# A change to a kernel

A Trainium2 kernel in raw Bass. Each change is traced through the code before it is run; then its result is given, and at the end why.

## The inputs

From the reference program:

~~~python
D_MODEL = 1024
BATCH = 1
SEQ = 256
DEPTH = 2
HEAD_DIM = 64
MOBA_HEADS = D_MODEL // (2 * HEAD_DIM)
NSA_HEADS = D_MODEL // (2 * HEAD_DIM)
NSA_KV_GROUPS = 2
NSA_HPG = NSA_HEADS // NSA_KV_GROUPS
MOBA_BLOCK = 256
MOBA_TOPK = 3
CMP_LEN = 32
CMP_STRIDE = 16
SLC_BLOCK = 64
SLC_TOPN = 16
WINDOW = 512
Q_CHUNK = 128
RMS_EPS = 1e-6
NEG = -1e9
FORCE_BONUS = 1e4
MOBA_W = MOBA_HEADS * HEAD_DIM
NSA_W = NSA_HEADS * HEAD_DIM
KV_W = NSA_KV_GROUPS * HEAD_DIM
SPLITS = [MOBA_W] * 4 + [NSA_W] + [KV_W] * 6 + [3 * NSA_HEADS] + [NSA_W]
D_IN = sum(SPLITS)
GRID_W = 64
NA_HEADS = 16
NA_HEAD_DIM = D_MODEL // NA_HEADS
NA_WIN_H = 8
NA_WIN_W = 16
MLA_HEADS = 16
MLA_Q_LORA = D_MODEL // 4
MLA_KV_LORA = D_MODEL // 8
MLA_NOPE = 64
MLA_ROPE = 32
MLA_V = 64
ROPE_THETA = 10000.0
Q_BLOCK = 128
FFN_DIM = 2816
N_EXPERTS = 8
TOP_K = 2
EXPERT_DIM = 1792
NORM_EPS = 1e-6
_drawn_inputs = setup_inputs
def setup_inputs(seed=0):
    out = dict(first_inputs(seed))
    for name, value in second_inputs(seed + 1).items():
        if name != "x":
            out[name + "_2"] = value
    return out
def setup_inputs(seed=0):
    import zlib
    import numpy as np
    out = dict(_drawn_inputs(seed))
    spreads = {}
    factors = {'pe_k': 8.0,
     'na_rpb_2': 8.0,
     'mla_q_norm_2': 8.0,
     'mla_kv_norm_2': 8.0,
     'final_norm_2': 5.639}
    for name, (base, spread) in spreads.items():
        noise = np.random.default_rng([zlib.crc32(name.encode()), seed]).standard_normal(out[name].shape)
        drawn = base * np.exp(spread * noise) if base else spread * noise
        out[name] = __import__('jax').numpy.asarray(drawn.astype(out[name].dtype))
    for name, factor in factors.items():
        out[name] = (out[name] * factor).astype(out[name].dtype)
    return out
~~~

## The kernel

This version passes the check below. Parts that the changes do not touch are left out, as marked.

~~~python
from contextlib import ExitStack
import numpy as np
import concourse.bass as bass
from concourse import mybir
F32 = mybir.dt.float32
F32R = mybir.dt.float32r
ALU = mybir.AluOpType
ACT = mybir.ActivationFunctionType
AX_X = mybir.AxisListType.X
P = 128
D = 1024
S = 256
MT = S // P
KT = D // P
HD = 64
STEP = 2048
RAW = 8
# ... lines 18 to 30 left out
PHASES = ["pre", "lay0", "lay1", "na", "ffn", "mla", "rt", "go"] + EXPERTS + ["more", "end"]
# ... lines 32 to 62 left out
def ada_steps(j):
    return [("ada", j, 0), ("ada", j, 1)]
def layer_steps(gates):
    place = [(6, 0, 0), (7, 0, 1), (8, 1, 0), (8, 1, 1), (9, 2, 0), (10, 2, 1), (10, 3, 0), (11, 3, 1),
             (12, 4, 0), (13, 4, 1), (13, 5, 0), (14, 5, 1)]
# ... lines 68 to 73 stand in the diff
    return out
def na_steps():
    halves = dict(zip(range(2, 14), (x for j in range(6) for x in ada_steps(j))))
# ... lines 77 to 82 left out
def ffn_steps():
    out, n = [], 0
    for s in range(FFN_SLOTS):
        out += [("w", n), ("w", n + 1)]
        n += 2
        if s >= 1:
            out += ada_steps(s - 1) + [("w", n)]
            n += 1
    return out + [("w", n)]
def mla_steps():
# ... lines 93 to 99 stand in the diff
    "ffn": ffn_steps(),
    "mla": mla_steps(),
}
STEPS.update({p: [("w", i) for i in range(3 * MOE_SLOTS)] for p in EXPERTS + ["more"]})
STEPS = {p: STEPS.get(p, []) for p in PHASES}
SPLITS = {p: sum(x[0] == "w" for x in STEPS[p]) for p in PHASES}
PARTS = {p: [x[1] for x in STEPS[p] if x[0] == "ada" and x[2] == 0] for p in PHASES}
# ... lines 107 to 137 left out
        for _ in range(reps):
# ... lines 139 to 151 left out
def raw_released(p, i):
    if STEPS[p][i][0] == "w":
        return "split_used", STEPS[p][i][1]
    return "raw_used", i
# ... lines 156 to 172 stand in the diff
    "bank7": {"lay": 1, "na": 1, "mla": 1},
    "brow": {"pre": 1, "lay": 1, "na": 1, "ffn": 2},
# ... lines 175 to 189 left out
    "consts": {"pre": 2},
    "counted": {"go": 1},
    "cout": {"lay": 2},
    "cout_used": {"lay": 2},
# ... lines 194 to 204 stand in the diff
    "g_tanh": {"lay": 1},
    "gg": {"lay": 1},
# ... lines 207 to 211 left out
    "hi": {"lay": 20, "na": 16, "ffn": 33, "mla": 9, "moe": 21, "more": 21},
    "k_sum": {"mla": 2},
# ... lines 214 to 220 stand in the diff
    "mean_x": {"lay0": 2, "lay1": 3, "na": 3, "ffn": 3, "mla": 3},
    "o_used": {"lay": 6, "na": 4, "mla": 4},
    "out_half": {"ffn": 1},
    "out_m0": {"lay": 1, "na": 1, "ffn": 1, "mla": 1},
    "over": {"go": 1},
    "par_in": {"pre": 1},
    "probs": {"lay": 48, "na": 32, "mla": 32},
    "probs_t": {"lay": 24, "na": 16, "mla": 16},
    "pt": {"lay": 24, "na": 16, "mla": 16},
# ... lines 230 to 236 stand in the diff
    "router": {"mla": 1, "rt": 1},
# ... lines 238 to 289 left out
class Signals:
    def __init__(self, nc, ctx):
        self.nc, self.ctx, self.sems, self.made = nc, ctx, {}, {}
    def sem(self, name):
        if name not in self.sems:
            self.sems[name] = self.ctx.enter_context(self.nc.semaphore(name))
        return self.sems[name]
# ... lines 297 to 308 left out
        self.sg = signals
        self.phase, self.rep = "pre", 0
        self.own, self.kept = {}, {}
    def enter(self, phase, rep=0):
        self.phase, self.rep = phase, rep
        self.own = self.kept[phase] = {}
    def resume(self, phase):
        self.phase, self.rep, self.own = phase, 0, self.kept[phase]
    def at(self, name, k, unit=1):
        v = self.sg.value(name, self.phase, self.rep, k)
        assert not isinstance(v, int) or v > 0, (name, self.phase, k, v)
        return self.sg.sem(name), v * unit
    def inc(self, name, unit=1):
        d = self.sg.made.setdefault(name, {})
        if not (isinstance(self.rep, int) and self.rep):
            d[self.phase] = d.get(self.phase, 0) + 1
        self.own[name] = self.own.get(name, 0) + 1
        return self.sg.sem(name), unit
    def last(self, name):
        return self.at(name, self.own[name])
def build(nc, dram):
    ctx = ExitStack()
    with ctx:
        at = [nc.sbuf_base + (-nc.sbuf_base) % 64]
# ... lines 333 to 339 left out
        raw = sb("raw", [P, RAW, STEP])
# ... lines 341 to 343 left out
        hh = sb("h_hi", [P, KT, S], F32R)
        hl = sb("h_lo", [P, KT, S], F32R)
# ... lines 346 to 348 left out
        acc = sb("acc", [P, 2, 512])
        brow = sb("brow", [1, D])
        par = sb("par", [P, dram["par"].shape[1]])
        cs = sb("cs", [P, 2, KT])
        modc = sb("modc", [P, 3, 16])
        ab = sb("ab", [P, 2, KT])
# ... lines 355 to 399 left out
        xn_l = nc.alloc_sbuf_tensor_at("xn_l", [P, MT, D], F32, offset=y_at)
# ... lines 401 to 436 left out
        row_no, before, token = rc[:, 0:S], rc[:, S:S + P], rc[:, S + P:S + P + MT]
# ... lines 438 to 461 left out
        PS = ctx.enter_context(nc.psum_tensor("PS", [P, 8, 512], F32))
# ... lines 463 to 484 left out
        LPS = [{}, {}]
# ... lines 486 to 496 left out
        sg = Signals(nc, ctx)
        x_rows = nc.dram_tensor("x_rows", (S, D), F32).ap()
        y_rows = nc.dram_tensor("y_rows", (1 + ROUNDS, P, D), F32).ap()
        settled = sg.sem("settled")
# ... lines 501 to 551 left out
        LAY_BANK = (0, 1, 2, 5, 6, 7) + (0, 1, 2, 0, 1, 2, 0, 1, 2, 0)
# ... lines 553 to 562 left out
        def _(sp):
            e = Count(sg)
            def stream(phase, rep, base, stride):
                for i in range(len(STEPS[phase])):
                    if RAW_NEED[phase][i] is not None:
                        sp.wait_ge(*e.at(*RAW_NEED[phase][i]))
# ... lines 569 to 577 stand in the diff
            for p in PHASES[:PHASES.index("more")]:
                if p == "pre":
                    e.enter(p)
                    sp.dma_start(par[:], dram["par"]).then_inc(*e.inc("par_in", 16))
                if p == "moe0":
# ... lines 583 to 600 left out
        def _(pool):
# ... lines 602 to 609 left out
            def mean(a, b, n, name):
# ... lines 611 to 613 left out
                pool.sem_inc(settled)
            def rstd(sq_wait, spans, sums="sq", done="rstd", name="mean_sq"):
                pool.wait_ge(*e.at(sums, sq_wait))
                pool.sem_inc(settled)
# ... lines 618 to 620 left out
            def rstd_halves(col, other, sums, done, name):
                pool.wait_ge(*e.at(sums, 2))
                pool.sem_inc(settled)
                mean(col, col + 1, D, name)
                pool.wait_ge(*e.at(sums, 3))
                pool.sem_inc(settled)
# ... lines 627 to 630 left out
                pool.sem_inc(settled)
                g.tensor_tensor(st[:, s_rs + col:s_rs + col + 1], st[:, s_ms + other:s_ms + other + 1],
                                st[:, s_half:s_half + 1], ALU.pow).then_inc(*e.inc(done))
            for name, n in (("x", MT), ("y", 1), ("split_used", SPL)):
                for _ in range(n):
                    g.memset(spare[:], 0.0).then_inc(*e.inc(name))
                    pool.wait_ge(*e.at(name, e.own[name]))
# ... lines 638 to 650 left out
            pool.wait_ge(*e.at("xn", 2))
# ... lines 652 to 706 left out
        def _(pe):
            t = nc.tensor
            e = Count(sg)
            def mm3(out, lhs, rhs, start, stop):
                t.matmul(out, lhs[0], rhs[0], start=start, stop=False, skip_group_check=True)
                t.matmul(out, lhs[0], rhs[1], start=False, stop=False, skip_group_check=True)
                return t.matmul(out, lhs[1], rhs[0], start=False, stop=stop, skip_group_check=True)
            def arrived(n):
                pe.wait_ge(*e.at("raw_used", STEP_OF_SPLIT[e.phase][n] + 1))
                return wh[:, SPL_AT[e.phase][n], :], wls[RAW_AT[e.phase][STEP_OF_SPLIT[e.phase][n]]]
            def keep_warm(n, bank):
                for _ in range(n):
                    t.matmul(PS[:, bank, :], ident, par[:, 0:512], start=True, stop=True)
            used = {}
            def bank_free(b):
                if used.get(b, 0):
                    pe.wait_ge(*e.at(f"bank{b}", used.get(b, 0)))
                used[b] = used.get(b, 0) + 1
            def tok_pieces(n, banks, width, first=True, fresh=False):
                for kh in range(2):
                    w = arrived(n + kh)
                    for ks in ((0, 1), (2, 3)) if fresh else ((0, 1, 2, 3),):
                        if fresh:
                            pe.wait_ge(*e.at("h", 2 * kh + ks[-1] // 2 + 1))
                        for m in range(MT):
                            if kh == 0 and ks[0] == 0 and first:
                                bank_free(banks[m])
                            for k in ks:
                                kt = kh * 4 + k
                                lhs = [a[:, kt, m * P:(m + 1) * P] for a in (hh, hl)]
                                rhs = [a[:, k * width:(k + 1) * width] for a in w]
                                last = mm3(PS[:, banks[m], 0:width], lhs, rhs, kt == 0, kt == KT - 1)
                                if m == MT - 1 and k == 3:
                                    last.then_inc(*e.inc("split_used"))
                                if k % 2 == 1:
                                    yield
            def feat_pieces(n, banks, order=(0, 1, 2, 3), fresh=False):
                for kh in range(2):
                    w = arrived(n + kh)
                    for ks in ((0, 1), (2, 3)) if fresh else ((0, 1, 2, 3),):
                        if fresh:
                            pe.wait_ge(*e.at("h", 2 * kh + ks[-1] // 2 + 1))
                        for i, f in enumerate(order):
# ... lines 750 to 752 left out
                            for k in ks:
                                kt = kh * 4 + k
                                lhs = [a[:, k * 512 + f * P:k * 512 + (f + 1) * P] for a in w]
                                last = mm3(PS[:, b, (i % 2) * S:(i % 2 + 1) * S], lhs, (hh[:, kt, :], hl[:, kt, :]),
                                           kt == 0 and i % 2 == 0, kt == KT - 1)
                            if i == 3 and ks[-1] == 3:
                                last.then_inc(*e.inc("split_used"))
                            yield
            def tok_slot(n, banks, width, first=True, fresh=False):
                for _ in tok_pieces(n, banks, width, first, fresh):
                    pass
            def feat_slot(n, banks, order=(0, 1, 2, 3), fresh=False):
                for _ in feat_pieces(n, banks, order, fresh):
                    pass
# ... lines 767 to 773 stand in the diff
                                        start=True, stop=True)
                else:
                    if j % 6 == 4:
                        pe.wait_ge(*e.at("brow", 0 if e.phase == "mla" else j // 6 + (e.phase != "lay0"), 16))
# ... lines 778 to 783 stand in the diff
                    for k in range(2):
# ... lines 785 to 789 left out
                pe.wait_ge(*e.at("xn", 1))
# ... lines 791 to 793 left out
                pe.wait_ge(*e.at("xn", 2))
# ... lines 795 to 798 left out
            def layer(l):
                e.resume("lay0") if l == 0 else e.enter("lay1")
                used.clear()
                LP = LPS[l]
# ... lines 803 to 811 left out
                def cmp2():
                    pe.wait_ge(*e.at("cmp_act", 1))
                    pe.sem_inc(settled)
# ... lines 815 to 882 left out
                def out_nsa():
                    for m in range(MT):
                        pe.wait_ge(*e.at("h", 5 + m))
                        for c in range(2):
# ... lines 887 to 890 left out
                            for k in range(4):
                                lhs = [a[:, 4 + k, m * P:(m + 1) * P] for a in (hh, hl)]
                                last = mm3(PS[:, b, :], lhs, [a[:, k * 512:(k + 1) * 512] for a in w], k == 0, False)
                                if m == 1 and k == 3:
                                    last.then_inc(*e.inc("split_used"))
                                if k % 2 == 1:
                                    yield
                def out_moba(m):
                    pe.wait_ge(*e.at("h", 7 + m))
                    for c in range(2):
# ... lines 901 to 904 left out
                        for k in range(4):
                            lhs = [a[:, k, m * P:(m + 1) * P] for a in (hh, hl)]
                            last = mm3(PS[:, PS_OUT[m] + c, :], lhs, [a[:, k * 512:(k + 1) * 512] for a in w],
                                       False, k == 3)
                        if m == 1:
# ... lines 910 to 926 stand in the diff
                fill, out = projections(), out_nsa()
                for i in range(LAY_TICKS):
                    if i == 15:
                        pe.wait_ge(*e.at(f"bank{LAY_BANK[10]}", lay_uses(10)))
                        pe.wait_ge(*e.at(f"bank{LAY_BANK[11]}", lay_uses(11)))
                    if i == 17:
                        pe.wait_ge(*e.at(f"bank{LAY_BANK[12]}", lay_uses(12)))
                        pe.wait_ge(*e.at(f"bank{LAY_BANK[13]}", lay_uses(13)))
                    if i + 1 < LAY_PAIRS:
# ... lines 936 to 942 stand in the diff
                    if i == 2:
# ... lines 944 to 987 left out
            def ffn():
                def down(s):
# ... lines 990 to 995 left out
                    for k, m, c in order:
                        lhs = [a[:, s % 2, k, m * P:(m + 1) * P] for a in (ah, al)]
# ... lines 998 to 1003 left out
                    last.then_inc(*e.inc("split_used"))
# ... lines 1005 to 1016 left out
            def expert(first=False):
                def up(s):
                    for kh in range(2):
# ... lines 1020 to 1026 left out
                        last.then_inc(*e.inc("split_used"))
# ... lines 1028 to 1034 left out
                def down(s):
# ... lines 1036 to 1044 left out
                    last.then_inc(*e.inc("split_used"))
# ... lines 1046 to 1070 left out
            def experts():
# ... lines 1072 to 1083 left out
                pe.wait_ge(*e.at("xn", 0))
# ... lines 1085 to 1098 left out
                with pe.Fori(0, MORE) as rep:
                    e.enter("more", rep)
                    with pe.If(count > rep):
                        expert()
                e.enter("end")
                t.matmul(PS[:, 3, 0:1], ident, ones[:, 0:1], start=True, stop=True).then_inc(*e.inc("downs_done"))
# ... lines 1105 to 1117 stand in the diff
                e.enter("na")
# ... lines 1119 to 1153 left out
                def out_piece(half, m, c):
# ... lines 1155 to 1157 left out
                    for k in range(4):
                        kt = 4 * half + k
                        lhs = [a[:, kt, m * P:(m + 1) * P] for a in (hh, hl)]
                        last = mm3(PS[:, 2 * m + c, :], lhs, [a[:, k * 512:(k + 1) * 512] for a in w],
                                   kt == 0, kt == KT - 1)
                        if k == 3 and m == 1:
                            last.then_inc(*e.inc("split_used"))
# ... lines 1165 to 1255 left out
            def latent():
                e.enter("mla")
                used.clear()
                def down():
                    for kh in range(2):
                        w = arrived(kh)
                        for ks in ((0, 1), (2, 3)) if kh == 0 else ((0, 1, 2, 3),):
                            pe.wait_ge(*e.at("h", 2 * kh + ks[-1] // 2 + 1))
                            for m in range(MT):
                                for k in ks:
                                    kt = kh * 4 + k
                                    lhs = [a[:, kt, m * P:(m + 1) * P] for a in (hh, hl)]
# ... lines 1268 to 1272 left out
                def q_sums(n):
                    w = arrived(n)
                    for j in range(4):
                        bank_free(j)
                        for a in range(2):
                            f = 2 * j + a
                            for k in range(2):
                                lhs = [x_[:, k * D + f * P:k * D + (f + 1) * P] for x_ in w]
# ... lines 1281 to 1284 left out
                def k_sums(half, banks):
                    w = arrived(3)
                    for i, b in enumerate(banks):
                        bank_free(b)
                        for a in range(2):
                            f = 4 * half + 2 * i + a
                            lhs = [x_[:, f * P:(f + 1) * P] for x_ in w]
                            last = mm3(PS[:, b, a * S:(a + 1) * S], lhs, (hh[:, 2, :], hl[:, 2, :]), a == 0, True)
                    last.then_inc(*e.inc("k_sum"))
                def v_sums(half, banks):
                    w = arrived(3)
                    for m, b in enumerate(banks):
                        bank_free(b)
                        lhs = [x_[:, 2, m * P:(m + 1) * P] for x_ in (hh, hl)]
# ... lines 1299 to 1333 left out
                def out_piece(half, m, c):
# ... lines 1335 to 1337 left out
                    for k in range(4):
                        kt = 4 * half + k
                        lhs = [a[:, kt, m * P:(m + 1) * P] for a in (hh, hl)]
# ... lines 1341 to 1436 left out
        def _(act):
# ... lines 1438 to 1440 left out
            def hi_to(n):
                for i in range(done[0], min(n, SPLITS[e.phase])):
                    step = STEP_OF_SPLIT[e.phase][i]
                    r = RAW_AT[e.phase][step]
                    act.wait_ge(*e.at(f"raw_in{r}", sum(q == r for q in RAW_AT[e.phase][:step + 1]), 16))
                    if SPL_NEED[e.phase][i] is not None:
                        act.wait_ge(*e.at(*SPL_NEED[e.phase][i]))
                    a.activation(wh[:, SPL_AT[e.phase][i], :], raws[r], ACT.Copy).then_inc(*e.inc("hi"))
                done[0] = max(done[0], min(n, SPLITS[e.phase]))
# ... lines 1450 to 1470 left out
            def h_hi():
                def scaled(b):
# ... lines 1473 to 1477 left out
                    for k in range(2):
                        kt = 2 * b + k
                        a.activation(hb[:, kt % 4, :], PS[:, 4 + b, k * S:(k + 1) * S], ACT.Identity,
                                     scale=ab[:, 0, kt:kt + 1], bias=ab[:, 1, kt:kt + 1]).then_inc(*e.inc("hb_act"))
                def hi(b):
                    a.activation(hh[:, 2 * b:2 * b + 2, :], hb[:, (2 * b) % 4:(2 * b) % 4 + 2, :],
                                 ACT.Copy).then_inc(*e.inc("h_hi"))
                act.wait_ge(*e.at("ab", 1))
                scaled(1)
                act.wait_ge(*e.at("hb", 1))
# ... lines 1488 to 1493 stand in the diff
                act.wait_ge(*e.at("hb_act", 4))
                hi(3)
                hi_to(LEAD)
            def get_brow(unit):
                act.dma_start(brow[:], dram["brow"][unit]).then_inc(*e.inc("brow", 16))
            def ada_out(j, buf):
                act.wait_ge(*e.at("ada_sum", PARTS[e.phase].index(j) + 1))
                j6 = j % 6
                if j6 < 4:
                    ins = a.activation(modc[:, buf, j6 * 4:j6 * 4 + 4], PS[:, 3, 0:4], ACT.Copy)
                else:
                    ins = a.activation(gate[buf][:, (j6 - 4) * 512:(j6 - 3) * 512], PS[:, 3, :], ACT.Copy)
                ins.then_inc(*e.inc("bank3"))
            def summed(n):
                act.wait_ge(*e.at("split_used", n + 2))
            def ffn():
                for s in range(FFN_SLOTS):
# ... lines 1511 to 1519 left out
                    for f in range(2):
                        q = 2 * s + f
                        act.wait_ge(*e.at(f"bank{gbank(q)}", uses_to(q)))
                        if s >= 2:
                            act.wait_ge(*e.at("split_used", ffn_down(s - 2) + 1))
# ... lines 1525 to 1553 left out
            def expert(block):
# ... lines 1555 to 1559 left out
                act.wait_ge(*e.at("split_used", 0))
# ... lines 1561 to 1610 left out
            e.enter("pre")
            get_brow(0)
            act.wait_ge(*e.at("par_in", 1, 16))
# ... lines 1614 to 1620 stand in the diff
                square(xn_l, m)
# ... lines 1622 to 1637 stand in the diff
                    e.resume("lay1")
                    squares_on(xn_l)
                    act.wait_ge(*e.at("y", 0))
                    act.dma_start(gpost[:], dram["gpost"][1]).then_inc(*e.inc("gpost", 16))
# ... lines 1642 to 1648 stand in the diff
                                           scale=table[:, f:f + 1])
                        if f % 2 == 1:
                            ins.then_inc(*e.inc(f"bank{b}"))
                def out_rows(s, dst):
                    for m in range(MT):
# ... lines 1654 to 1660 stand in the diff
                        b = LAY_BANK[1]
                        for g in range(2):
                            r = slice(g * HD, (g + 1) * HD)
# ... lines 1664 to 1697 left out
                def hi_part(n, half, m, bank):
                    act.wait_ge(*e.at("turned", 4 + n))
                    act.wait_ge(*e.at("split_used", 16))
                    a.activation(hh[:, 4 * half:4 * half + 4, m * P:(m + 1) * P],
                                 PS[:, bank, :].rearrange("p (k s) -> p k s", k=4), ACT.Copy).then_inc(*e.inc("h_hi"))
                def copy_pt(i):
                    n = 2 * PAIRS[i]["nk"]
                    act.wait_ge(*e.at("probs_t", i + 1))
# ... lines 1706 to 1712 stand in the diff
                if l == 0:
                    ada_out(4, 1)
                hi_to(8)
                slot(2)
                gl = vsw[:, :, 256:280]
                for m in range(MT):
                    act.wait_ge(*e.at(f"bank{LAY_BANK[4 + m]}", 1))
# ... lines 1720 to 1763 left out
                following, xn = (("lay1", xn_l), ("na", xn_n))[l]
                start(following)
                e.resume(f"lay{l}")
                for c, col in enumerate((3, 7)):
                    act.wait_ge(*e.at("split_used", 19 + c))
# ... lines 1769 to 1776 left out
            def neighbourhood():
# ... lines 1778 to 1783 left out
                def slot(s):
# ... lines 1785 to 1860 left out
            def latent():
# ... lines 1862 to 1918 left out
                for i in range(MLA_TICKS):
# ... lines 1920 to 1923 left out
                    if i == 0:
                        keys(1, (0, 1))
                        act.wait_ge(*e.at("split_used", 4))
# ... lines 1927 to 1942 left out
            def routing():
# ... lines 1944 to 1952 left out
                def normed(m):
                    act.wait_ge(*e.at("rstd", m + 1))
                    a.activation(xn_f[:, m, :], x[:, m, :], ACT.Copy,
                                 scale=st[:, s_rs + m:s_rs + m + 1]).then_inc(*e.inc("xn"))
                    act.wait_ge(*e.last("xn"))
# ... lines 1958 to 1985 left out
        def _(dve):
# ... lines 1987 to 1989 left out
            def link(ins):
                name = "dve" if e.phase != "end" else "dve_end"
                ins.then_inc(*e.inc(name))
                dve.wait_ge(*e.last(name))
            def raw_to(n):
                ph = e.phase
                for i in range(done[0], min(n, len(STEPS[ph]))):
                    step, r = STEPS[ph][i], RAW_AT[ph][i]
                    if step[0] == "w":
                        s = SPL_AT[ph][step[1]]
                        dve.wait_ge(*e.at("hi", step[1] + 1))
                        v.tensor_tensor(wls[r], raws[r], wh[:, s, :].bitcast(F32),
                                        ALU.subtract).then_inc(*e.inc("raw_used"))
                        dve.wait_ge(*e.last("raw_used"))
# ... lines 2004 to 2012 stand in the diff
                        for k in range(4):
                            kt = kh * 4 + k
                            w = raw[:, r, k * 512:(k + 1) * 512]
                            if kt == 0:
                                ins = v.tensor_scalar(dst, w, c[:, kt:kt + 1], None, ALU.mult)
                            else:
                                ins = v.scalar_tensor_tensor(out=dst, in0=w, scalar=c[:, kt:kt + 1], in1=dst,
                                                             op0=ALU.mult, op1=ALU.add)
                            if k < 3:
                                link(ins)
                            else:
                                ins.then_inc(*e.inc("raw_used"))
                                dve.wait_ge(*e.last("raw_used"))
                    done[0] = i + 1
            def split_to(n):
                ph = e.phase
                n = min(n, SPLITS[ph])
                raw_to(STEP_OF_SPLIT[ph][n - 1] + 1)
# ... lines 2031 to 2033 left out
            def normed(xn, m):
                dve.wait_ge(*e.at("rstd_x", m + 1))
                v.tensor_scalar(xn[:, m, :], x[:, m, :], st[:, s_rs + m:s_rs + m + 1], None,
                                ALU.mult).then_inc(*e.inc("xn"))
                dve.wait_ge(*e.last("xn"))
            def hand_on(following, xn=None):
                block = e.phase
                start(following)
                split_to(1)
# ... lines 2043 to 2049 stand in the diff
                    dve.wait_ge(*e.at("h_hi", b + 1))
                    v.tensor_tensor(hl[:, 2 * b:2 * b + 2, :], hb[:, (2 * b) % 4:(2 * b) % 4 + 2, :],
                                    hh[:, 2 * b:2 * b + 2, :].bitcast(F32), ALU.subtract).then_inc(*e.inc("h"))
                    dve.wait_ge(*e.last("h"))
                def scaled(b):
                    dve.wait_ge(*e.at("turned", b + 1))
                    for k in range(2):
                        kt = 2 * b + k
                        ins = v.tensor_scalar(hb[:, kt % 4, :], PS[:, 4 + b, k * S:(k + 1) * S],
                                              wa[:, kt:kt + 1], wb[:, kt:kt + 1], ALU.mult, ALU.add)
                        if k == 0:
                            link(ins)
                    ins.then_inc(*e.inc("hb"))
                    dve.wait_ge(*e.last("hb"))
# ... lines 2064 to 2072 stand in the diff
                if gpre is not None:
                    link(v.scalar_tensor_tensor(out=ab[:, 0, :], in0=modc[:, buf, 8:16], scalar=1.0, in1=gpre,
                                                op0=ALU.add, op1=ALU.mult))
                else:
                    link(v.tensor_scalar(ab[:, 0, :], modc[:, buf, 8:16], 1.0, None, ALU.add))
                v.tensor_copy(ab[:, 1, :], modc[:, buf, 0:8]).then_inc(*e.inc("ab"))
                dve.wait_ge(*e.last("ab"))
# ... lines 2080 to 2091 left out
            def ffn():
                for s in range(FFN_SLOTS):
                    n = ffn_up(s)
                    split_to(4 if s == 0 else n + 2 + LEAD)
                    dve.wait_ge(*e.at("split_used", n + 2))
# ... lines 2097 to 2168 left out
            def experts():
# ... lines 2170 to 2172 left out
                both = rank[:].rearrange("p m x -> p (m x)")
# ... lines 2174 to 2213 left out
                with dve.Fori(0, MORE) as rep:
                    start("more", rep)
                    with dve.If(count > rep):
                        expert()
                        dve.sem_inc(settled)
# ... lines 2219 to 2247 left out
            e.enter("pre")
            c2 = pcol("cc").rearrange("p (c k) -> p c k", c=2)
# ... lines 2250 to 2262 stand in the diff
                    done[0] = 0
                else:
# ... lines 2265 to 2275 stand in the diff
                if l == 1:
                    gate_post()
                def steps_to(kind, n, half=None):
                    step = ("w", n) if kind == "w" else ("ada", n + 6 * (l == 0), half)
                    raw_to(STEPS[e.phase].index(step) + 1)
                def logits(i):
# ... lines 2282 to 2286 left out
                    dve.sem_inc(settled)
# ... lines 2288 to 2293 left out
                def gate_of(m, c):
                    gates = vsw[:, m, 256:280].rearrange("p (h c) -> p h c", c=3)
# ... lines 2296 to 2349 left out
                def cmp_y(m):
# ... lines 2351 to 2353 left out
                    dst = tmpo[:] if m == 0 else y[:, 1, 512:1024]
# ... lines 2355 to 2397 left out
                def lo_part(n, half, m, bank):
                    dve.wait_ge(*e.at("h_hi", 4 + n))
                    cols = (slice(None), slice(4 * half, 4 * half + 4), slice(m * P, (m + 1) * P))
# ... lines 2401 to 2408 stand in the diff
                    link(v.tensor_copy(kk[0:HD, g:g + 4:3, :], src[:, :, 0:S:2]))
# ... lines 2410 to 2416 left out
                link(v.tensor_copy(kk[:, 2, 0:16], LP["pek"]))
                v.tensor_copy(kk[:, 5, 0:16], LP["pev"]).then_inc(*e.inc("kk"))
                dve.wait_ge(*e.last("kk"))
                split_to(8)
# ... lines 2421 to 2427 stand in the diff
                        logits(i + 1)
# ... lines 2429 to 2469 left out
                following, xn = (("lay1", xn_l), ("na", xn_n))[l]
                hand_on(following)
                halves = [slice(c * 512, (c + 1) * 512) for c in range(2)]
                for c in range(2):
                    dve.wait_ge(*e.at("split_used", 19 + c))
# ... lines 2475 to 2488 left out
            def neighbourhood():
# ... lines 2490 to 2492 left out
                def logits(i):
# ... lines 2494 to 2498 left out
                    dve.sem_inc(settled)
# ... lines 2500 to 2557 left out
            def latent():
# ... lines 2559 to 2562 left out
                own = lambda m: (slice(None), slice(0, 3), slice(m * P, (m + 1) * P))
# ... lines 2564 to 2709 left out
            for m in range(MT):
                other = r8[:, m].unsqueeze(1).broadcast_to([P, 8, 8])
                own = r8[:, m].unsqueeze(2).broadcast_to([P, 8, 8])
# ... lines 2713 to 2793 left out
def kernel(**inputs):
# ... lines 2795 to 2836 left out
    for l in range(2):
# ... lines 2838 to 2840 left out
        slots = [np.concatenate([part(0), part(1), part(2), part(4)], axis=1), q,
# ... lines 2842 to 2847 stand in the diff
        emit(f"lay{l}", blocks, units[0:2] if l == 0 else units[2:3])
# ... lines 2849 to 2917 left out
~~~

## The check

Each version is built for the chip and then run in the instruction-level simulator with its race detector on. The run must end, and the outputs must be finite and agree with the reference within bounds. A version can fail by a data race, a semaphore race, a deadlock, NaN or inf, wrong values, a read of memory that it has not written, or a refusal by the build. The simulator fills memory that was never written with NaN and refuses most reads of bytes that still belong to an earlier tile.

## Change 1, to the kernel above

~~~diff
--- before.py
+++ after.py
@@ -68,6 +68,8 @@
     out = []
     for n in range(20):
         out.append(("w", n))
+        if gates and n == 1:
+            out += ada_steps(1) + ada_steps(3)
         if gates and n in (2, 3, 4, 5):
             out.append(("ada", 4 + (n - 2) // 2, n % 2))
         out += [("ada", j + 6 * gates, half) for after, j, half in place if after == n]
@@ -93,7 +95,7 @@
     out = [("w", n) for n in range(9)]
     return out[:7] + ada_steps(10) + ada_steps(11) + out[7:]
 STEPS = {
-    "pre": [x for j in range(4) for x in ada_steps(j)],
+    "pre": ada_steps(0) + ada_steps(2),
     "lay0": layer_steps(True),
     "lay1": layer_steps(False),
     "na": na_steps(),
@@ -156,17 +158,17 @@
 RAW_AT, RAW_NEED = ring_plan(RAW, {p: len(STEPS[p]) for p in PHASES}, raw_released, widened)
 SPL_AT, SPL_NEED = ring_plan(SPL, SPLITS, lambda p, i: ("split_used", i))
 COUNTS = {
-    "ab": {"lay": 1, "na": 1, "ffn": 1, "mla": 2},
+    "ab": {"lay0": 2, "lay1": 1, "na": 1, "ffn": 1, "mla": 2},
     "act": {"ffn": 22},
     "act_hi": {"ffn": 22, "moe": 7, "more": 7},
     "act_lo": {"moe": 7, "more": 7},
     "act_tok": {"moe": 7, "more": 7},
     "act_turned": {"moe": 7, "more": 7},
-    "ada_sum": {"pre": 4, "lay0": 8, "lay1": 6, "na": 6, "ffn": 10, "mla": 2},
+    "ada_sum": {"pre": 2, "lay0": 10, "lay1": 6, "na": 6, "ffn": 10, "mla": 2},
     "bank0": {"lay": 5, "na": 3, "ffn": 8, "mla": 3},
     "bank1": {"lay": 4, "na": 3, "ffn": 7, "mla": 3},
     "bank2": {"lay": 4, "na": 3, "ffn": 7, "mla": 3},
-    "bank3": {"pre": 4, "lay0": 8, "lay1": 6, "na": 6, "ffn": 10, "mla": 5},
+    "bank3": {"pre": 2, "lay0": 10, "lay1": 6, "na": 6, "ffn": 10, "mla": 5},
     "bank4": {"mla": 1},
     "bank5": {"lay": 1, "na": 1, "mla": 1},
     "bank6": {"lay": 1, "na": 1, "mla": 1},
@@ -194,11 +196,12 @@
     "cprobs": {"lay": 2},
     "cprobs_t": {"lay": 1},
     "cpt": {"lay": 1},
+    "cs_set": {"pre": 1},
     "cs_tanh": {"pre": 1},
     "cscores": {"lay": 1},
     "down_m0": {"mla": 1},
     "downs_done": {"end": 1},
-    "dve": {"pre": 26, "lay0": 94, "lay1": 82, "na": 47, "ffn": 89, "mla": 41, "rt": 10, "go": 23, "moe0": 11, "moe1": 7, "moe2": 7, "moe3": 7, "moe4": 7, "moe5": 7, "moe6": 7, "moe7": 7, "more": 7},
+    "dve": {"pre": 7, "lay0": 108, "lay1": 82, "na": 47, "ffn": 89, "mla": 41, "rt": 10, "go": 23, "moe0": 11, "moe1": 7, "moe2": 7, "moe3": 7, "moe4": 7, "moe5": 7, "moe6": 7, "moe7": 7, "more": 7},
     "dve_end": {"end": 22},
     "final": {"end": 3},
     "fnorm": {"rt": 1},
@@ -214,7 +217,7 @@
     "kk": {"lay": 1},
     "kr": {"mla": 2},
     "kr_set": {"mla": 2},
-    "lc_in": {"pre": 1},
+    "lc_in": {"lay0": 1},
     "logits": {"lay": 48, "na": 32, "mla": 16},
     "mc": {"mla": 1},
     "mean_sq": {"lay": 3, "mla": 4, "rt": 2, "end": 3},
@@ -230,7 +233,7 @@
     "pv": {"lay": 24, "na": 16, "mla": 16},
     "q_sum": {"mla": 6},
     "ranked": {"go": 1},
-    "raw_used": {"pre": 8, "lay0": 36, "lay1": 32, "na": 28, "ffn": 53, "mla": 13, "moe": 21, "more": 21},
+    "raw_used": {"pre": 4, "lay0": 40, "lay1": 32, "na": 28, "ffn": 53, "mla": 13, "moe": 21, "more": 21},
     "rc": {"rt": 1},
     "rexp": {"go": 1},
     "rmax": {"go": 1},
@@ -569,9 +572,9 @@
                     r = RAW_AT[phase][i]
                     src = rep * stride + base + i if not isinstance(rep, int) else base + i
                     sp.dma_start(raws[r], dram["ws"][src]).then_inc(*e.inc(f"raw_in{r}", 16))
-                    if phase == "pre" and i == 3:
+                    if phase == "pre" and i == 1:
                         sp.dma_start(x[:], dram["x"]).then_inc(*e.inc("x_in", 16))
-                    if phase == "pre" and i == len(STEPS[phase]) - 1:
+                    if phase == "lay0" and i == 5:
                         sp.dma_start(lc[:], dram["lc"]).then_inc(*e.inc("lc_in", 16))
             base = 0
             first = None
@@ -767,7 +770,7 @@
             def ada(j):
                 pe.wait_ge(*e.at("raw_used", [i for i, s in enumerate(STEPS[e.phase]) if s == ("ada", j, 1)][0] + 1))
                 bank_free(3)
-                a = acc[:, j % 2, :]
+                a = acc[:, PARTS[e.phase].index(j) % 2, :]
                 if j % 6 < 4:
                     for c in range(4):
                         last = t.matmul(PS[:, 3, c:c + 1], a[:, c * P:(c + 1) * P], ones[:, 0:1],
@@ -778,6 +781,20 @@
                     t.matmul(PS[:, 3, :], ones[:], a, start=True, stop=False)
                     c = (j % 6 - 4) * 512
                     last = t.matmul(PS[:, 3, :], ones[0:1, :], brow[0:1, c:c + 512], start=False, stop=True)
+                last.then_inc(*e.inc("ada_sum"))
+            def ada_direct(j):
+                bank_free(3)
+                for kh in range(2):
+                    i = STEPS[e.phase].index(("ada", j, kh))
+                    r = RAW_AT[e.phase][i]
+                    pe.wait_ge(*e.at(f"raw_in{r}", sum(q == r for q in RAW_AT[e.phase][:i + 1]), 16))
+                    if kh == 0:
+                        pe.wait_ge(*e.at("cs_set", 1))
+                    for c in range(4):
+                        for k in range(4):
+                            last = t.matmul(PS[:, 3, c:c + 1], raw[:, r, k * 512 + c * P:k * 512 + (c + 1) * P],
+                                            cs[:, 0, kh * 4 + k:kh * 4 + k + 1], start=kh == 0 and c == 0 and k == 0,
+                                            stop=kh == 1 and k == 3, skip_group_check=True)
                 last.then_inc(*e.inc("ada_sum"))
             def turn(src, banks_free=4, first=0, second=0, bank=0):
                 def part(b, m):
@@ -910,17 +927,38 @@
                             last.then_inc(*e.inc("split_used"))
                     if m == 0:
                         last.then_inc(*e.inc("out_m0"))
+                def first_half(n):
+                    kh, slot = divmod(n, 2)
+                    w, banks = arrived(n), LAY_BANK[2 * slot:2 * slot + 2]
+                    for ks in ((0, 1, 2, 3),) if slot else ((0, 1), (2, 3)):
+                        if slot == 0:
+                            pe.wait_ge(*e.at("h", 2 * kh + ks[-1] // 2 + 1))
+                        for f in range(4):
+                            b = banks[f // 2]
+                            if kh == 0 and ks[0] == 0 and f % 2 == 0:
+                                bank_free(b)
+                            for k in ks:
+                                kt = kh * 4 + k
+                                lhs = [a[:, k * 512 + f * P:k * 512 + (f + 1) * P] for a in w]
+                                last = mm3(PS[:, b, (f % 2) * S:(f % 2 + 1) * S], lhs, (hh[:, kt, :], hl[:, kt, :]),
+                                           kt == 0 and f % 2 == 0, kt == KT - 1)
+                    last.then_inc(*e.inc("split_used"))
                 if l == 1:
                     turn(xn_l, first=4)
                 keep_warm(2, 0)
-                feat_slot(0, LAY_BANK[0:2], fresh=True)
-                feat_slot(2, LAY_BANK[2:4])
+                first_half(0)
+                first_half(1)
+                if l == 0:
+                    ada(1)
+                    ada(3)
+                first_half(2)
+                first_half(3)
                 if l == 0:
                     ada(4)
                 tok_slot(4, LAY_BANK[4:6], 280)
                 if l == 0:
                     ada(5)
-                pe.wait_ge(*e.at("lc_in", 0, 16))
+                pe.wait_ge(*e.at("lc_in", 1 - l, 16))
                 for b in LAY_BANK[1:6]:
                     pe.wait_ge(*e.at(f"bank{b}", 1))
                 scores(0)
@@ -936,7 +974,7 @@
                         scores(i + 1)
                     if i == 0:
                         if l == 0:
-                            pe.wait_ge(*e.at("bank3", 2))
+                            pe.wait_ge(*e.at("bank3", 4))
                         cmp1()
                     if i in (2, 5):
                         pe.wait_ge(*e.at("bank3", used[3]))
@@ -1105,13 +1143,11 @@
             e.enter("pre")
             pe.wait_ge(*e.at("par_in", 1, 16))
             pe.wait_ge(*e.at("consts", 2))
-            for j in range(2):
-                ada(j)
+            keep_warm(5, 4)
+            ada(0)
+            ada_direct(2)
             e.enter("lay0")
             turn(xn_l)
-            e.resume("pre")
-            for j in range(2, 4):
-                ada(j)
             for l in range(2):
                 layer(l)
             def neighbourhood():
@@ -1488,6 +1524,11 @@
                 hi(0)
                 act.wait_ge(*e.at("hb_act", 2))
                 hi(1)
+                if e.phase == "lay0":
+                    hi_to(2)
+                    ada_out(1, 1)
+                    ada_out(3, 1)
+                    act.wait_ge(*e.at("ab", 2))
                 scaled(3)
                 act.wait_ge(*e.at("hb", 2))
                 hi(2)
@@ -1614,7 +1655,6 @@
             act.wait_ge(*e.at("consts", 2))
             c2 = pcol("cc").rearrange("p (c k) -> p c k", c=2)
             a.activation(cs[:], c2, ACT.Tanh, scale=0.5).then_inc(*e.inc("cs_tanh"))
-            ada_out(0, 1)
             act.wait_ge(*e.at("x_in", 1, 16))
             e.enter("lay0")
             for m in range(MT):
@@ -1622,16 +1662,10 @@
             act.wait_ge(*e.at("y", 0))
             act.dma_start(gpost[:], dram["gpost"][0]).then_inc(*e.inc("gpost", 16))
             e.resume("pre")
-            ada_out(1, 1)
+            ada_out(0, 1)
+            ada_out(2, 1)
             e.resume("lay0")
             hi_to(1)
-            e.resume("pre")
-            ada_out(2, 1)
-            e.resume("lay0")
-            hi_to(2)
-            e.resume("pre")
-            ada_out(3, 1)
-            e.resume("lay0")
             def layer(l):
                 unit = 6 if l == 0 else 0
                 if l == 1:
@@ -1642,7 +1676,7 @@
                     get_brow(2)
                 h_hi()
                 def scaled_q(s, dst, table):
-                    act.wait_ge(*e.at("lc_in", 0, 16))
+                    act.wait_ge(*e.at("lc_in", 1 - l, 16))
                     for f in range(4):
                         b = LAY_BANK[2 * s + f // 2]
                         ins = a.activation(dst[:, f, :], PS[:, b, (f % 2) * S:(f % 2 + 1) * S], ACT.Identity,
@@ -1654,7 +1688,7 @@
                         b = LAY_BANK[2 * s + m]
                         a.activation(dst[:, m, :], PS[:, b, 0:dst.shape[2]], ACT.Copy).then_inc(*e.inc(f"bank{b}"))
                 def slot(s):
-                    summed(2 * s)
+                    summed(2 * s if s else 1)
                     if s == 0:
                         if l == 0:
                             act.wait_ge(*e.at("zeros", 0))
@@ -1706,7 +1740,7 @@
                     if i >= 2:
                         act.wait_ge(*e.at("pv", i - 1))
                     a.activation(ptp[:, i % 2, 0:n], PS[:, PS_PT, 0:n], ACT.Copy).then_inc(*e.inc("pt"))
-                hi_to(5)
+                hi_to(6)
                 slot(0)
                 hi_to(7)
                 slot(1)
@@ -2004,9 +2038,9 @@
                     elif step[0] == "ada":
                         _, j, kh = step
                         dve.wait_ge(*e.at(f"raw_in{r}", sum(q == r for q in RAW_AT[ph][:i + 1]), 16))
-                        dst = acc[:, j % 2, :]
+                        q = PARTS[ph].index(j)
+                        dst = acc[:, q % 2, :]
                         if kh == 0:
-                            q = PARTS[ph].index(j)
                             if q >= 2:
                                 dve.wait_ge(*e.at("ada_sum", q - 1))
                         c = cs[:, 0 if ph in ("pre", "lay0") else 1, :]
@@ -2043,7 +2077,7 @@
                 if xn is not None:
                     normed(xn, 0)
                 e.resume(block)
-            def norm(xn, wa, wb):
+            def norm(xn, wa, wb, between=None):
                 if e.phase != "lay0":
                     normed(xn, 1)
                 def lo(b):
@@ -2064,9 +2098,20 @@
                 scaled(0)
                 lo(0)
                 lo(1)
+                if between is not None:
+                    between()
                 scaled(2)
                 lo(2)
                 lo(3)
+            def make_ab_half(half, buf, bcol, gpre):
+                both = lambda a: a.rearrange("p (a k) -> p a k", a=2)[:, :, 4 * half:4 * half + 4]
+                own, k = both(modc[:, buf, :]), slice(4 * half, 4 * half + 4)
+                dve.wait_ge(*e.at("bank3", 2 * half))
+                link(v.tensor_tensor(own, own, both(bcol), ALU.add))
+                link(v.scalar_tensor_tensor(out=ab[:, 0, k], in0=own[:, 1], scalar=1.0, in1=gpre[:, k],
+                                            op0=ALU.add, op1=ALU.mult))
+                v.tensor_copy(ab[:, 1, k], own[:, 0]).then_inc(*e.inc("ab"))
+                dve.wait_ge(*e.last("ab"))
             def make_ab(buf, bcol, gpre=None):
                 dve.wait_ge(*e.at("bank3", 0))
                 link(v.tensor_tensor(modc[:, buf, :], modc[:, buf, :], bcol, ALU.add))
@@ -2250,13 +2295,17 @@
             dve.wait_ge(*e.at("cs_tanh", 1))
             dve.wait_ge(*e.at("consts", 2))
             link(v.scalar_tensor_tensor(out=cs[:], in0=cs[:], scalar=1.0, in1=c2, op0=ALU.add, op1=ALU.mult))
-            link(v.tensor_scalar(cs[:], cs[:], 0.5, None, ALU.mult))
-            raw_to(5)
+            v.tensor_scalar(cs[:], cs[:], 0.5, None, ALU.mult).then_inc(*e.inc("cs_set"))
+            dve.wait_ge(*e.last("cs_set"))
+            raw_to(2)
             e.enter("lay0")
             for m in range(MT):
                 normed(xn_l, m)
             e.resume("pre")
-            raw_to(99)
+            dve.wait_ge(*e.at("ada_sum", 2))
+            for _ in range(2):
+                e.inc("raw_used")
+                dve.sem_inc(sg.sem("raw_used"))
             def layer(l):
                 if l == 0:
                     e.resume("lay0")
@@ -2265,11 +2314,18 @@
                     e.resume("lay1")
                 split_to(1)
                 LP = LPS[l]
-                make_ab(1, LP["bcol"], LP["gpre"])
-                norm(xn_l, ab[:, 0, :], ab[:, 1, :])
+                def second_features():
+                    raw_to(STEPS["lay0"].index(("ada", 3, 1)) + 1)
+                    make_ab_half(1, 1, LP["bcol"], LP["gpre"])
+                if l == 0:
+                    make_ab_half(0, 1, LP["bcol"], LP["gpre"])
+                    norm(xn_l, ab[:, 0, :], ab[:, 1, :], second_features)
+                else:
+                    make_ab(1, LP["bcol"], LP["gpre"])
+                    norm(xn_l, ab[:, 0, :], ab[:, 1, :])
                 def gate_post():
                     if l == 0:
-                        dve.wait_ge(*e.at("bank3", 2))
+                        dve.wait_ge(*e.at("bank3", 4))
                     dve.wait_ge(*e.at("gpost", 1, 16))
                     v.tensor_tensor(gate[0][:], gate[1][:], gpost[:], ALU.mult).then_inc(*e.inc("gg"))
                     dve.wait_ge(*e.last("gg"))
@@ -2401,8 +2457,8 @@
                     v.tensor_tensor(hl[cols], PS[:, bank, :].rearrange("p (k s) -> p k s", k=4),
                                     hh[cols].bitcast(F32), ALU.subtract).then_inc(*e.inc("h"))
                     dve.wait_ge(*e.last("h"))
-                split_to(5)
-                dve.wait_ge(*e.at("split_used", 2))
+                split_to(6)
+                dve.wait_ge(*e.at("split_used", 3))
                 b = LAY_BANK[0]
                 for g in range(2):
                     src = PS[g * HD:(g + 1) * HD, b, :].rearrange("p (w s) -> p w s", w=2)
@@ -2421,7 +2477,7 @@
                 dve.wait_ge(*e.at("g_tanh", 1))
                 gl = vsw[:, :, 256:280]
                 link(v.tensor_scalar(gl, gl, 0.5, 0.5, ALU.mult, ALU.add))
-                dve.wait_ge(*e.at("lc_in", 0, 16))
+                dve.wait_ge(*e.at("lc_in", 1 - l, 16))
                 logits(0)
                 for i in range(LAY_TICKS):
                     if i + 1 < LAY_PAIRS:
@@ -2842,6 +2898,7 @@
                  np.concatenate([part(3), part(5), w[:, 3328:3352]], axis=1), w[:, 3352:3864],
                  w[:, 0:512], w[:, 512:1024], w[:, 1024:1536], w[:, 1536:2048]]
         blocks = [b for s in slots for b in halves(s)]
+        blocks[1:3] = blocks[2:0:-1]
         out = [halves(a["w_out"][l][:, c:c + 512]) for c in (0, 512)]
         blocks += [out[c][half] for half in (1, 0) for c in range(2)]
         cks.append(np.stack([ktiles(a[n][l]).reshape(P, 16, HD) for n in ("w_ck1", "w_cv1")], axis=2).reshape(P, -1))
~~~

### Trace

1. The hunks in order.
- `layer_steps(True)` gains ada 1 and 3 after w1. `pre` shrinks to ada 0 and 2.
- COUNTS: `ab`, `ada_sum`, `bank3`, `cs_set`, `dve`, `lc_in`, `raw_used`.
- SP: the x load moves to pre step 1, the lc load to lay0 step 5.
- PE: the `acc` slot goes by PARTS index. `ada_direct` (raw slots, `cs`, bank 3) and `first_half` (banks 0, 1, 2, 5) are new. There are new `bank3` and `lc_in` values and `keep_warm(5, 4)`.
- ACT: ada 1 and 3 are copied inside `h_hi`; `summed(1)`; `hi_to(6)`.
- DVE: `acc` slot, `between`, `make_ab_half`, `cs_set`, two bare increments of `raw_used`, `split_to(6)`, `split_used` 3.
- Host: `blocks[1:3]` is swapped.

2. Step lists. `pre` is (0,0), (0,1), (2,0), (2,1), in raw slots 0 to 3. lay0 is w0 0, w1 1, a10 2, a11 3, a30 4, a31 5, w2 6, a40 7, w3 8, a41 9, w4 10, a50 11, w5 12, a51 13, w6 14, and so on. Together they hold 4 + 40 = 44 steps, as 8 + 36 did, so the eight-slot ring starts lay1 at the same place.

3. Counts. `raw_used` pre is 2 from `raw_to(2)` plus two `e.inc`, which is 4. lay0 is 20 w plus 20 ada halves, which is 40. `dve` pre is one link plus two steps of three, which is 7. lay0 is 94 + 12 for four ada steps + 2 for the second half of ab, which is 108. `bank3` and `ada_sum` are 2 and 10 (ada 1, 3, 4, 5, 6 to 11). `ab` in lay0 is 2. All agree.

4. `ada_direct(2)`. Its lhs is a [128,128] F32 slice of raw, its rhs a [128,1] F32 column of `cs`, both in SBUF; the output is one PSUM column. The only `start` is at kh 0, c 0, k 0. By the Trainium skill's page on PSUM, it clears the bits of the whole bank over the written quadrants, so columns 1 to 3 overwrite at their first matmul and add afterwards. Their bits are not cleared again. The sum over eight kt of w times cs matches what DVE and the ones matmul formed.

5. Who orders its reads? raw slots 2 and 3: PE waits for `raw_in2` and `raw_in3` at 16. `cs`: DVE's last write increments `cs_set`, and PE waits for it. Bank 3: `bank_free(3)` waits for `bank3` 1, from `ada_out(0,1)`. Reuse of slot 2 by lay0 step 6 needs the third `raw_used`, given by `dve.sem_inc` after `dve.wait_ge(*e.at("ada_sum", 2))`. A bare increment is no completion signal for queued engine work, but the reader is PE, whose matmul carries `ada_sum`. Earlier DVE increments of `raw_used` were awaited through `e.last`. Closed.

6. Does that wait hang? ACT does its squares from x, then `ada_out(0)`, which needs `raw_to(2)`, already past on DVE. PE then runs the direct sum. Nothing in that chain needs a later DVE instruction. `keep_warm(5, 4)` follows the waits for `par_in` and `consts`; only PE writes bank 4 before the turn.

7. Does `used.clear()` lose protection for bank 3 at ada(1) in lay0? `bank_free(3)` then waits for nothing. But `first_half(0)` comes first and waits for `h` 1 and 2. DVE gives those after `make_ab_half(0)`, which waits for `bank3` at lay0 0, meaning both pre copies. Closed.

8. Does `first_half(1)` hit bank 5 too early? LAY_BANK[2:4] is (2, 5), and `scaled(1)` on ACT reads bank 5. `first_half(0)` has waited for `h` 2, which is `lo(1)`; that waits for `h_hi` 2, which is `hi(1)`, after `hb_act` 2, the end of `scaled(1)`. Bank 5 is free. Banks 6 and 7 are touched only at `tok_slot(4)`, after `first_half(2)` has waited for `h` 4.

9. Accumulation. In each bank, `start` is on f even at kt 0. f odd follows in the same bank with cleared bits. Groups in banks 0, 1, 2 and 5 stay open while ada 1 and 3 start only in bank 3. `first_half(2)` and `(3)` have no `start`, and stop at kt 7. No printed matmul enters these four banks between the halves.

10. Weights. `blocks[2:0:-1]` is [b2, b1], so w0 to w3 are slot 0 kh 0, slot 1 kh 0, slot 0 kh 1, slot 1 kh 1. `divmod(n, 2)` gives the same. Slot 0 is complete at the third `split_used`; ACT's `summed(1)` waits for 3 and DVE waits for 3. Slot 1 is complete at 4, `summed(2)`.

11. The loop between engines in lay0. DVE: split w0, ab half 0, `scaled(0)`, `lo(0)`, `lo(1)`, then `raw_to(6)`. That needs `hi` 2, from the new `hi_to(2)` after `hi(1)`. PE runs halves 0 and 1 on `raw_used` 1 and 2, then ada(1) on 4. ACT's `ada_out(1)` gives `bank3` 1, PE's ada(3) uses it with `raw_used` 6, and ACT's `ada_out(3)` gives `bank3` 2. DVE makes half 1 and gives `ab` 2, and ACT goes on to `scaled(3)`. No wait points back.

12. Halves of `modc`. Half 0 is columns 0:4 and 8:12 (ada 0, 2); half 1 is 4:8 and 12:16 (ada 1, 3). ACT writes half 1 only after its wait for `ab` 1, so half 0's in-place add is finished. DVE reads half 1 after `bank3` 2. ACT reads `ab` 6 and 7 after `ab` 2, DVE 4 and 5 after its own wait.

13. `acc`. lay0 PARTS is [1, 3, 4, ...]. ada 1 takes slot 0, which ada(0) read; DVE has passed `ada_sum` 2. ada 4 is q 2 and waits for `ada_sum` 1; a50 is q 3 and waits for 2; a60 is q 4 and waits for 3, ada(4). In lay1, `make_ab` waits for all `bank3` before any ada step. PE and DVE use the same index.

14. `split_to(6)` in lay0 reaches step 12. Steps 8 and 9 need `split_used` 1 and 2; steps 10 to 12 need `raw_used` of a10, a11, a30. All come from work already past. w5's place in `wh` depends on SPL, which is left out; even a release by w3 would come from `first_half(3)`, which needs only w3 and h. In lay1 the same halves need only h and splits, so `hi_to(6)` can finish.

15. `lc_in`. The increment is now in lay0, and the waits use `1 - l`: k 1 in lay0, k 0 in lay1, both 16. `LP["pek"]` is read before DVE's wait, but where LP lies is left out; `bcol` and `gpre` of the same dictionary are read earlier, before any lc wait. PE's compressed scores stand behind its `lc_in` wait.

16. Fixed numbers on `bank3` in lay0. `cmp1` and `gate_post` mean "ada 5 copied out"; that copy is now the fourth, and both say 4. `brow` waits are untouched. The host's `emit` is left out, but the printed call still passes units 0 and 1 for lay0, which hold ada 1 and 3.

17. No fault was found. The riskiest new access is the early write of bank 5 in `first_half(1)`; `pe.wait_ge(*e.at("h", 2 * kh + ks[-1] // 2 + 1))` in `first_half(0)` closes it. Second is the reuse of raw slots 2 and 3, closed by DVE's wait for `ada_sum` 2. What doubt remains lies in left-out lines with fixed counts. The forecast is that the version passes.

Verdict before the run: it passes the check (chance of passing: 86 in 100).

### Result

The version passed the check. It also gave the right result on a Trainium2 chip.

## Why change 1 passed

A near version failed with a data race:

~~~text
RaceCondition: Single-core race (core 0)
READ(modc_61) without proper synchronization with prior op WRITE(modc_61) which is DVE instruction #300, but this READ is only synchronized with DVE instructions through #299.
Prior Instruction I-12950 : DVE TensorTensor wait:S[bank3]>=12 out=[dt.float32@modc_61_set+16:[[48, 128], [1, 16]]] in=[dt.float32@modc_61_set+16:[[48, 128], [1, 16]], dt.float32@par_59_set+448:[[771, 128], [1, 16]]] op=AluOpType.add  update:S[dve]++1
[cut]
~~~

From that version to this one:

~~~diff
--- before.py
+++ after.py
@@ -202,5 +202,5 @@
     "down_m0": {"mla": 1},
     "downs_done": {"end": 1},
-    "dve": {"pre": 7, "lay0": 107, "lay1": 82, "na": 47, "ffn": 89, "mla": 41, "rt": 10, "go": 23, "moe0": 11, "moe1": 7, "moe2": 7, "moe3": 7, "moe4": 7, "moe5": 7, "moe6": 7, "moe7": 7, "more": 7},
+    "dve": {"pre": 7, "lay0": 108, "lay1": 82, "na": 47, "ffn": 89, "mla": 41, "rt": 10, "go": 23, "moe0": 11, "moe1": 7, "moe2": 7, "moe3": 7, "moe4": 7, "moe5": 7, "moe6": 7, "moe7": 7, "more": 7},
     "dve_end": {"end": 22},
     "final": {"end": 3},
~~~

The easiest break is the fixed count of `dve`. `link` increments it and then waits for `e.last(name)`, whose value rests on the COUNTS of all earlier phases.

In lay0 the old 94 grows by 12, since ada 1 and 3 add four half steps with three links each. It grows by 2 more, since two `make_ab_half` calls make four links where `make_ab` made two. That is 108, the printed value. `pre` is 1 + 6 = 7.

The near version had 107, so from lay1 on every `link` on `dve` (all phases but `end`, which counts `dve_end`) waited for one increment too few and could be met before its own instruction ended. Its message names the TensorTensor add on modc with `wait:S[bank3]>=12`. With `bank3` at 2 in `pre` and 10 in lay0, that is `make_ab` in lay1. The unordered read is likely the `scalar_tensor_tensor` that follows, synchronized only through #299 of the needed #300.

The rule comes from the message and the code. The Trainium skill's page on VectorE agrees that the DRAIN does not make a same-engine read after write safe. The near version on a chip: not run.

The new schedule holds as well: bank 5 is written after `h` 2, raw slots 2 and 3 are released after `ada_sum` 2, and the half 1 columns of `modc` are written after `ab` 1.

The trace in hindsight. The forecast was right. Step 3 decided it: 94 + 12 + 2 = 108 for `dve` in lay0 is exactly what the near version missed by one. Steps 5, 7, 8, 11 and 12 close the new order of raw slots, bank 3, bank 5 and `modc`, and their numbers recount correctly. Step 14 rested on the left-out SPL, step 15 on the left-out place of `LP["pek"]`, and step 16 on the left-out `emit`; the pass and the correct chip result settle these doubts for this version. Step 17 ranked bank 5 as the riskiest access and did not name the count.

To carry over. When a change moves or adds self-waited instructions in a kernel whose wait values come from a fixed per-phase table, recount each phase's increments. A total one too small leaves every wait on that semaphore in the later phases one increment short.
